# A change to a kernel

A Trainium2 kernel in Tile. Each change is traced through the code before it is run; then its result is given, and at the end why.

## The inputs

From the reference program:

~~~python
D_MODEL = 2048
BATCH = 1
SEQ = 256
DEPTH = 2
N_A = DEPTH // 2
N_B = DEPTH - N_A
N_HEADS = 16
HEAD_DIM = D_MODEL // N_HEADS
CONV_WIDTH = 3
D_FF = 4 * D_MODEL
BLOCK_Q = 128
NORM_EPS = 1e-6
kernel_name = "yoco_shortconv_stickbreaking_sandwich"
_drawn_inputs = setup_inputs
def setup_inputs(seed: int = 0) -> dict:
    key = jax.random.key(seed)
    ks = jax.random.split(key, 16)
    D = D_MODEL
    f32 = jnp.float32
    def nrm(k, shape, fan_in):
        return jax.random.normal(k, shape, f32) * (fan_in ** -0.5)
    def gain(k, shape):
        return 1.0 + 0.02 * jax.random.normal(k, shape, f32)
    return {
        "x": jax.random.normal(ks[0], (BATCH, SEQ, D), f32),
        "a_w_in": nrm(ks[1], (N_A, D, 3 * D), D),
        "a_conv_w": nrm(ks[2], (N_A, CONV_WIDTH, D), CONV_WIDTH),
        "a_w_out": nrm(ks[3], (N_A, D, D), D),
        "kv_norm_g": gain(ks[4], (D,)),
        "w_kv": nrm(ks[5], (D, 2 * D), D),
        "b_w_q": nrm(ks[6], (N_B, D, D), D),
        "b_w_o": nrm(ks[7], (N_B, D, D), D),
        "mix_pre_g": gain(ks[8], (DEPTH, D)),
        "mix_post_g": gain(ks[9], (DEPTH, D)),
        "mlp_pre_g": gain(ks[10], (DEPTH, D)),
        "mlp_post_g": gain(ks[11], (DEPTH, D)),
        "mlp_w_up": nrm(ks[12], (DEPTH, D, D_FF), D),
        "mlp_w_down": nrm(ks[13], (DEPTH, D_FF, D), D_FF),
    }
def setup_inputs(seed=0):
    import zlib
    import numpy as np
    out = dict(_drawn_inputs(seed))
    spreads = {}
    factors = {'kv_norm_g': 17.354, 'mix_post_g': 2.961, 'mlp_pre_g': 3.238, 'mlp_post_g': 3.686}
    for name, (base, spread) in spreads.items():
        noise = np.random.default_rng([zlib.crc32(name.encode()), seed]).standard_normal(out[name].shape)
        drawn = base * np.exp(spread * noise) if base else spread * noise
        out[name] = __import__('jax').numpy.asarray(drawn.astype(out[name].dtype))
    for name, factor in factors.items():
        out[name] = (out[name] * factor).astype(out[name].dtype)
    return out
~~~

## The kernel

This version passes the check below. Parts that the changes do not touch are left out, as marked.

~~~python
from heapq import heappop, heappush
import numpy as np
import concourse.bass as bass
import concourse.tile as tile
from concourse import mybir
from concourse._compat import with_exitstack
F32 = mybir.dt.float32
F32R = mybir.dt.float32r
AF = mybir.ActivationFunctionType
ALU = mybir.AluOpType
P = 128
D = 2048
T = 256
NB = T // P
KD = D // P
FF = 4 * D
NH = 16
EPS = 1e-6
LEAD = 6
CH = 8
CW = CH * P
HALF = CW // 2
EDGE = 4
OUT_EDGE = 6
LEAD_UP = 6
ALONE = 8
RING = 7
RAW = 5
AHEAD = 4
CALM = 12
UNIT = 1.36
TURNS = ((4.0, 5.5, 13.8, 19.5), (3.4, 6.0, 14.8, 21.0))
ROUNDS = (7.2, 15.4)
KV_FIRST = 1.3
KV_TURNS = ((6.0, 14.0, 19.0), (4.6, 7.4, 15.5, 20.5))
KV_LATE = (10.1, 12.5, 23.0)
SQUARES = 0.5
TILE_HIGH = 0.227
TILE_LOW = 0.12
FIRST = 2
WARM = 8
LATER = 7
STEPS = 8
NF = FF // STEPS // P
UP_BANK = 2
DOWN_BANKS = {(0, 0): 3, (0, 1): 4, (1, 0): 5, (1, 1): UP_BANK, 1: 6, 5: 7, 6: 0, 7: 1}
LAST_BANKS = [[6, 7], [0, 1]]
SEVEN = [((0, 1, 2, 3),) * 2] * (STEPS - 1) + [((0,), ())]
ORDER = ((0, 1, 2, 3), (1, 2, 3, 0))
IN_N = [j * KD + i for i in range(KD) for j in range(3)]
def lead_then_rows(ns, lead):
    return [(k, n) for k in range(KD) for n in ns[:lead]] + [(k, n) for n in ns[lead:] for k in range(KD)]
IN_LEAD = [(k, n) for k in range(KD) for n in IN_N[:LEAD]]
IN_TILES = IN_N[LEAD : 3 * KD // 2] + [2 * KD + i for i in range(KD // 2, KD)]
IN_UNITS = [("tile", i) for i in range(4)]
IN_UNITS += [unit for i in range(KD) for unit in (("pair", i), ("tile", 4 + i))]
IN_UNITS += [("tile", i) for i in range(4 + KD, len(IN_TILES))]
IN_AT = {unit: KD * LEAD // CH + 2 * i for i, unit in enumerate(IN_UNITS)}
IN_BANKS = [0, 1, 7] + [6] * (KD + 1) + [0, 1, 2, 0, 1, 3]
IN_PAIR_BANKS = {1: 0, (0, 0): 1, (0, 1): 2, 5: 3, 6: 4, 7: 5, (1, 0): 7}
TURN_BANKS = ((4, 5), (6, 7))
UP_FIRST = lead_then_rows(list(range(NF)), LEAD_UP)
UP_ORDER = lead_then_rows(list(range(NF)), 0)
def band_of(e, h):
    return 1 - (h + e) % 2
def step_chunks(e):
    return [
        (kind, c)
        for h in range(2) for i, m in enumerate(ORDER[h])
        for kind, c in [("up", 8 * h + 2 * i + t) for t in range(2)]
        + [("dn", band_of(e, h) * 8 + 2 * m + t) for t in range(2)]
    ]
G_KV, G_MIX1, G_C0, G_C1, G_C2 = range(5)
B_POST0, B_MLP0, B_MPOST0, B_POST1, B_MLP1, B_MPOST1 = range(6)
@with_exitstack
def trunk(ctx, tc, x, xT, vecs, rows, ws, out):
    nc = tc.nc
    ctx.enter_context(tc.manual_schedule(engines={mybir.EngineType.PE}))
    const = ctx.enter_context(tc.tile_pool(name="const", bufs=1))
    stat = ctx.enter_context(tc.tile_pool(name="stat", bufs=8))
    res = ctx.enter_context(tc.tile_pool(name="res", bufs=8))
    stream_x = ctx.enter_context(tc.tile_pool(name="h", bufs=NB))
    act = ctx.enter_context(tc.tile_pool(name="act", bufs=8))
    wpool = ctx.enter_context(tc.tile_pool(name="w", bufs=RAW))
    wsplit = ctx.enter_context(tc.tile_pool(name="ws", bufs=RING))
    psum = ctx.enter_context(tc.tile_pool(name="ps", bufs=1, space=bass.MemoryType.PSUM))
    gv = const.tile([P, 5, KD], F32, name="gv")
    def g(i, k):
        return gv[:, i, k : k + 1]
    ones = const.tile([P, P], F32, name="ones")
    nc.vector.memset(ones[:], 1.0)
    eps = const.tile([P, 1], F32, name="eps")
    nc.vector.memset(eps[:], EPS)
    def selected(pool, name, pattern, op, multiplier):
        t = pool.tile([P, P], F32, name=name)
        nc.gpsimd.affine_select(
            out=t[:], in_=ones[:], pattern=[[pattern, P]], compare_op=op,
            fill=0.0, base=0, channel_multiplier=multiplier,
        )
        return t
    ident = selected(const, "ident", 1, ALU.is_equal, -1)
    nc.scalar.preload_act_table_set("sqrt_and_others")
    def bank(i, name):
        return psum.tile([P, 512], F32, tag=f"b{i}", name=name)
    stream = []
    class Weights:
        def __init__(self, ap, gains=None):
            self.ap, self.gains = ap, gains
            self.base = len(stream)
            stream.extend((self, c) for c in range(ap.shape[0]))
    raw, parts, early = {}, {}, {}
# ... lines 112 to 115 left out
    def load_one():
        i = count["loaded"]
        if i >= len(stream):
            return
        w, c = stream[i]
        t = wpool.tile([P, CW], F32, tag="raw", name=f"raw{i}")
        n = HALF if i < FIRST else CW
        for a in range(0, CW, n):
            last_load[0] = nc.sync.dma_start(t[:, a : a + n], w.ap[c, :, a : a + n])
        raw[i] = t
        count["loaded"] += 1
    def pieces_of(i):
        w, c = stream[i]
        gains = w.gains(c) if w.gains else [None] * (4 if i < FIRST else 1)
        n = CW // len(gains)
        return [(slice(j * n, (j + 1) * n), gain) for j, gain in enumerate(gains)]
    def high_parts(i):
        while count["loaded"] <= i:
            load_one()
        hi = wsplit.tile([P, CW], F32R, tag="hi", name=f"whi{i}")
        lo = wsplit.tile([P, CW], F32R, tag="lo", name=f"wlo{i}")
        for j, (at, gain) in enumerate(pieces_of(i)):
            rounded = nc.scalar.activation(
                hi[:, at], raw[i][:, at], AF.Copy, scale=1.0 if gain is None else gain
            )
            if j < 2:
                early[i] = rounded
            if not count["apart"]:
                low_part(hi, lo, raw[i], at, gain)
        parts[i] = hi, lo
    def low_part(hi, lo, t, at, gain):
        if gain is None:
            nc.vector.tensor_tensor(lo[:, at], t[:, at], hi[:, at].bitcast(F32), op=ALU.subtract)
        else:
            nc.vector.scalar_tensor_tensor(
                lo[:, at], t[:, at], gain, hi[:, at].bitcast(F32), op0=ALU.mult, op1=ALU.subtract
            )
    def low_parts(until=None):
        while lows and (until is None or lows[0] <= until):
            i = lows.pop(0)
            for at, gain in pieces_of(i):
                low_part(*parts[i], raw[i], at, gain)
            raw.pop(i)
            load_one()
            if until is None:
                break
    def split_seven(i):
        while count["loaded"] <= i + 1:
            load_one()
        a, b = raw.pop(i), raw.pop(i + 1)
        sums = sevens[i].tile([P, 4, HALF], F32, tag="gpre", name="sums", bufs=1)
        t1, t2, t3, t4 = (sums[:, j, :] for j in range(4))
# ... lines 168 to 171 left out
        for name, src in (("a", b11), ("b", b[:]), ("t", sums[:, 0:2, :]), ("u", sums[:, 2:4, :])):
            n = 1 if name == "a" else 2
            src = src if n == 1 or name == "b" else src.rearrange("p a b -> p (a b)")
            hi = wsplit.tile([P, CW], F32R, tag="hi", name=f"whi{i}{name}")
            lo = wsplit.tile([P, CW], F32R, tag="lo", name=f"wlo{i}{name}")
            at = slice(0, n * HALF)
            nc.scalar.activation(hi[:, at], src, AF.Copy)
            low_part(hi, lo, src, at, None)
            factors += [(hi[:, j * HALF : (j + 1) * HALF], lo[:, j * HALF : (j + 1) * HALF]) for j in range(n)]
# ... lines 181 to 184 left out
    def split_one():
        i = count["split"]
        if i in sevens:
            split_seven(i)
            return
        high_parts(i)
        count["split"] += 1
        if count["apart"]:
            lows.append(i)
        else:
            raw.pop(i)
            load_one()
    def chunk(i, low=True):
        while count["split"] <= min(i + (AHEAD if i >= CALM else 2), len(stream) - 1, max(i, count["limit"])):
            split_one()
        if low:
            low_parts(i)
        return parts[i]
    def operand(name):
        return act.tile([P, 4, 2, NB, P], F32R, tag="x4", name=name)
    def part_of(xs, k, b, i):
        return xs[k // 4][:, k % 4, i, b, :]
    def split_tile(xs, k, src):
        hi, lo = xs[k // 4][:, k % 4, 0, :, :], xs[k // 4][:, k % 4, 1, :, :]
        src = src.rearrange("p (b t) -> p b t", b=NB)
        nc.scalar.activation(hi, src, AF.Copy)
        nc.vector.tensor_tensor(lo, src, hi.bitcast(F32), op=ALU.subtract)
    def transposed(src, to):
        for j in range(4):
            nc.tensor.transpose(to[:, j * P : (j + 1) * P], src[:, j * P : (j + 1) * P], ident[:])
        return to[:].rearrange("p (k t) -> p k t", k=4)
    def four_sums(to, a11, a21, a12, a22):
        s1, s2, s3, s4 = to
        for t, v, w, op in (
            (s1, a21, a22, ALU.add), (s2, s1, a11, ALU.subtract), (s3, a11, a21, ALU.subtract), (s4, a12, s2, ALU.subtract),
        ):
            nc.vector.tensor_tensor(t, v, w, op=op)
    def seven_products(x, sums, factors):
        b11, b21, b22, t1, t2, t3, t4 = factors
        s1, s2, s3, s4 = sums
        return (
            (1, x[0][0], b11), ((0, 0), x[1][0], b21), ((0, 1), s4, b22), (5, s1, t1), (6, s2, t2), (7, s3, t3),
            ((1, 0), x[1][1], t4),
        )
    def operand_from(src, x4, b, to):
        t = transposed(src, to)
        hi, lo = x4[:, :, 0, b, :], x4[:, :, 1, b, :]
        rounded = nc.scalar.activation(hi, t, AF.Copy)
        nc.vector.tensor_tensor(lo, t, hi.bitcast(F32), op=ALU.subtract)
        return rounded
    clock = {"us": 0.0, "seq": 0}
    due = []
    def at(delay, fn):
        heappush(due, (clock["us"] + delay, clock["seq"], fn))
        clock["seq"] += 1
    def spent(us):
        clock["us"] += us
        while due and due[0][0] <= clock["us"]:
            heappop(due)[2]()
    def allow(n):
        count["limit"] += n
        while count["split"] <= count["limit"]:
            split_one()
    class Group:
        def __init__(self, first, n, xs, banks, evict, ks=1):
            self.first, self.n, self.xs, self.banks, self.evict, self.ks = first, n, xs, banks, evict, ks
            self.ps = {}
            self.start = None
        def half(self, b, c, i):
            hi, lo = chunk(self.first + i)
            if (b, c) not in self.ps:
                self.ps[b, c] = bank(self.banks[b][c], f"acc{b}{c}")
            ps = self.ps[b, c]
            for k in range(self.ks):
                a = (k if self.ks == 2 else c) * HALF
                a = slice(a, a + HALF)
                xh, xl = (part_of(self.xs, i * self.ks + k, b, j) for j in range(2))
                nc.tensor.matmul(ps[:], xh, hi[:, a], start=i == 0 and k == 0, stop=False)
                nc.tensor.matmul(ps[:], xh, lo[:, a], start=False, stop=False)
                nc.tensor.matmul(ps[:], xl, hi[:, a], start=False, stop=i == self.n - 1 and k == self.ks - 1)
        def unit(self, b, i):
            for c in range(len(self.banks[b])):
                self.half(b, c, i)
            if i == self.n - 1:
                for c in range(len(self.banks[b])):
                    self.evict(b, c, self.ps.pop((b, c)))
            spent(UNIT)
        def both(self, i):
            for b in range(NB):
                self.unit(b, i)
        def last_units(self, b, edge):
            for c in range(2):
                for i in range(self.n - edge, self.n):
                    self.half(b, c, i)
                    if i == self.n - 1:
                        self.evict(b, c, self.ps.pop((b, c)))
                    spent(UNIT / 2)
# ... lines 282 to 297 left out
    def tbank():
        turned["i"] += 1
        return bank(turned["banks"][turned["i"] % 2], "tr")
    h = [None] * NB
    def piece(t, c):
        return t[:, c * 512 : (c + 1) * 512]
    def small(tag, cols=1, bufs=8):
        return stat.tile([P, cols], F32, tag=tag, name=tag, bufs=bufs)
    def inverse_root(total, bias, scale=1.0 / D):
        r = small("rstd")
        nc.scalar.activation(r[:], total, AF.Sqrt, bias=bias, scale=scale)
        nc.vector.reciprocal(r[:], r[:])
        return r
    class Norms:
        edge = EDGE
        def __init__(self, pool, gpost, gpre=None):
            self.pool, self.gpost, self.gpre = pool, gpost, gpre
            self.ss = [small("ss", 4) for _ in range(NB)]
            self.bias = [None] * NB
            self.mg = [[None] * 4 for _ in range(NB)]
            self.x4 = [None] * 4
            self.hs = [None] * NB
            self.r = [None] * NB
            self.u = {}
        def dump(self):
            return self.pool.tile([P, 512], F32, tag="sq", name="sq", bufs=1)
        def post(self, b, c, src, to, scale=None):
# ... lines 325 to 338 left out
        def add_up(self, b):
            t = self.bias[b] = small("bias")
            with tc.high_priority():
                nc.vector.tensor_tensor(t[:], self.ss[b][:, 0:1], self.ss[b][:, 1:2], op=ALU.add)
                nc.vector.tensor_tensor(t[:], t[:], self.ss[b][:, 2:3], op=ALU.add)
                nc.vector.tensor_scalar(t[:], t[:], 1.0 / D, EPS, op0=ALU.mult, op1=ALU.add)
        def gained(self, b, c, src, to, scale=None):
            with tc.high_priority():
                if scale is None:
                    nc.vector.tensor_tensor(to, src, piece(self.gpost, c), op=ALU.mult)
                else:
                    nc.vector.scalar_tensor_tensor(
                        to, src, scale, piece(self.gpost, c), op0=ALU.mult, op1=ALU.mult
                    )
            self.mg[b][c] = to
# ... lines 354 to 373 left out
        def second(self):
            allow(3)
            self.residual(1, 0)
            self.input(1, 0)
            self.residual(1, 1)
            at(TURNS[1][0] - 0.1, lambda: self.enter(1, 0))
            at(TURNS[1][0] - 0.05, lambda: self.input(1, 1))
            at(TURNS[1][0], low_parts)
            at(TURNS[1][0], lambda: allow(1))
            at(TURNS[1][1] - 0.1, lambda: self.enter(1, 1))
# ... lines 384 to 400 left out
        def over(self):
            low_parts(1 << 30)
            count["apart"] = False
            self.order.__exit__(None, None, None)
            for b in range(NB):
                at(SQUARES, lambda b=b: self.squares(b))
        def residual(self, b, c):
            with tc.high_priority():
                nc.vector.scalar_tensor_tensor(
                    piece(h[b], c), self.mg[b][c], self.r[b][:], piece(h[b], c), op0=ALU.mult, op1=ALU.add
                )
        def input(self, b, c):
            self.u[b, c] = piece(h[b], c)
            if self.gpre is not None:
                t = self.u[b, c] = self.pool.tile([P, 6 * P], F32, tag="hg", name="hg", bufs=5)[:, :512]
                with tc.high_priority():
                    nc.vector.tensor_tensor(t, piece(h[b], c), piece(self.gpre, c), op=ALU.mult)
        def enter(self, b, c):
            if self.x4[c] is None:
                self.x4[c] = operand("u4")
            with tc.high_priority():
                self.entered = operand_from(self.u.pop((b, c)), self.x4[c], b, tbank())
            if c == 2:
                self.square(b, 2)
                allow(1)
                low_parts()
        def square(self, b, c):
            nc.scalar.activation(
                self.dump()[:], piece(h[b], c), AF.Square, accum_out=self.hs[b][:, c : c + 1]
            )
        def begin(self):
            allow(0)
            count["apart"] = True
            self.order = tc.manual_schedule(engines={mybir.EngineType.DVE, mybir.EngineType.Activation})
            self.order.__enter__()
        def squares(self, b):
            s = self.hs[b]
            with tc.issue_after(self.entered.ins), tc.high_priority():
                if s is None:
                    s = self.hs[b] = small("hs", 4)
                    for c in range(3):
                        self.square(b, c)
                self.square(b, 3)
            nc.vector.tensor_tensor(s[:, 0:2], s[:, 0:2], s[:, 2:4], op=ALU.add)
            nc.vector.tensor_tensor(s[:, 0:1], s[:, 0:1], s[:, 1:2], op=ALU.add)
            self.hs[b] = inverse_root(s[:, 0:1], eps[:])
    class KeyNorms(Norms):
        def result_square(self, b, c, src, to, scale=None):
            with tc.high_priority():
                nc.scalar.activation(
                    self.dump()[:], src, AF.Square, scale=1.0 if scale is None else scale,
                    accum_out=self.ss[b][:, c : c + 1],
                )
        def root(self, b):
            with tc.high_priority():
                self.r[b] = inverse_root(self.ss[b][:, 3:4], self.bias[b][:])
            self.residual(b, 0)
            self.input(b, 0)
        def post(self, b, c, *what):
# ... lines 460 to 471 left out
            else:
                self.gained(*self.due.pop())
                self.add_up(1)
                self.root(1)
                low_parts()
                self.due.append(what)
                at(KV_TURNS[1][0], self.second)
                for i in range(1, 4):
# ... lines 480 to 483 left out
                for i in range(NB):
                    at(KV_LATE[2], lambda i=i: self.squares(i))
        def between(self, what):
            self.enter(0, 0)
            self.result_square(*what)
            self.residual(0, 1)
            self.input(0, 1)
            allow(1)
            self.due.append(what)
        def second(self):
            self.enter(1, 0)
            allow(1)
            for what in self.due:
                self.gained(*what)
            self.residual(1, 1)
            self.input(1, 1)
        def rest(self, c):
            for b in range(NB):
                self.residual(b, c)
                self.input(b, c)
        def turn(self, b, c):
            self.enter(b, c)
            if c == 1:
                low_parts()
                allow(1)
                if b:
                    self.rest(2)
        def enter(self, b, c):
            if self.x4[c] is None:
                self.x4[c] = operand("u4")
            with tc.high_priority():
                self.entered = operand_from(self.u.pop((b, c)), self.x4[c], b, tbank())
        def over(self):
            low_parts(1 << 30)
            count["apart"] = False
            count["limit"] = 1 << 30
            self.order.__exit__(None, None, None)
    class OutNorms(Norms):
        edge = OUT_EDGE
        def begin(self):
            self.order = tc.manual_schedule(engines={mybir.EngineType.DVE, mybir.EngineType.Activation})
            self.order.__enter__()
        def post(self, b, c, src, to, scale=None):
            t = self.pool.tile([P, 6 * P], F32, tag="hg", name="mgg", bufs=5)[:, :512] if c > 1 else to
            nc.scalar.activation(
                self.dump()[:], src, AF.Square, scale=1.0 if scale is None else scale,
                accum_out=self.ss[b][:, c : c + 1],
            )
            self.gained(b, c, src, t, scale)
# ... lines 533 to 536 left out
            elif c == 3:
                self.r[b] = inverse_root(self.ss[b][:, 3:4], self.bias[b][:])
                for i in range(3):
                    self.residual(b, i, [b * i % 2])
# ... lines 541 to 543 left out
        def residual(self, b, c, queues):
            n = 512 // len(queues)
            for i, q in enumerate(queues):
                a = slice(c * 512 + i * n, c * 512 + (i + 1) * n)
                nc.vector.scalar_tensor_tensor(
                    h[b][:, a], self.mg[b][c][:, i * n : (i + 1) * n], self.r[b][:], h[b][:, a],
                    op0=ALU.mult, op1=ALU.add,
                )
                (nc.scalar if q else nc.sync).dma_start(out[b * P : (b + 1) * P, a], h[b][:, a])
    def row(pool, i, tag):
        t = pool.tile([P, D], F32, tag=tag, name=tag, bufs=1)
        nc.gpsimd.dma_start(t[:], rows[i])
        return t
    def k_gains(i, tiles):
        return lambda c: [g(i, (c * tiles + j) % KD) for j in range(tiles)]
    W = {"in": Weights(ws["in"]), "out": Weights(ws["out"])}
    def mlp_weights(i):
        for step in range(STEPS + 1):
            W["mlp", i, step] = Weights(ws[f"mlp{i}{step}"])
    mlp_weights(0)
    W["v", 0] = Weights(ws["v0"], k_gains(G_KV, 1))
    for j in range(4):
        W["k", j] = Weights(ws[f"k{j}"], k_gains(G_KV, 2))
        W["q", j] = Weights(ws[f"q{j}"], k_gains(G_MIX1, 2))
    W["v", 1] = Weights(ws["v1"], k_gains(G_KV, 1))
    W["wo"] = Weights(ws["wo"])
    mlp_weights(1)
    def result():
        return res.tile([P, 512], F32, tag="mg", name="mg")[:]
    def convolution(tmp):
        rot = {"i": -1}
        def next_bank(name):
            rot["i"] += 1
            return bank(rot["i"] % 8, name)
        def tiny(tag, name=None, bufs=3, cols=T):
            return tmp.tile([P, cols], F32, tag=tag, name=name or tag, bufs=bufs)
        hpair = {}
        def load_x(q):
            if q < KD // 2:
                hpair[q] = res.tile([P, 2 * T], F32, tag="mg", name="x")[:]
                nc.sync.dma_start(hpair[q], xT[:, KD + q * 2 * T : KD + (q + 1) * 2 * T])
        gx = tmp.tile([P, KD + 2 * T], F32, tag="gx", name="gx", bufs=1)
        nc.sync.dma_start(gx[:], xT[:, : KD + 2 * T])
        hpair[0] = gx[:, KD:]
        for q in (1, 2):
            load_one()
            load_one()
            load_x(q)
        nc.sync.dma_start(gv[:], vecs.rearrange("p (g k) -> p g k", g=5))
        at_lead = {kn: i for i, kn in enumerate(IN_LEAD)}
        u = [operand("u4") for _ in range(4)]
        acc = tmp.tile([P, 2 * T], F32, tag="acc", name="acc", bufs=1)
        warm = bank(7, "warm")
        for _ in range(WARM):
            nc.tensor.matmul(warm[:, :P], ones[:], ones[:], start=True, stop=True)
        def mm(tiles, at, parts=(0, 1)):
            for part in parts:
                for ps, k, n in tiles:
                    i = at(k, n)
                    w = chunk(i // CH)[part][:, i % CH * P : (i % CH + 1) * P]
                    xs = u[k // 4][:, k % 4].rearrange("p a b t -> p (a b t)")
                    cols = T if part else 2 * T
                    nc.tensor.matmul(
                        ps[:, :cols], w, xs[:, :cols], start=k == 0 and part == parts[0],
                        stop=k == KD - 1 and part == parts[1], skip_group_check=parts[0] == 1,
                    )
        def combined(ps):
            b = tiny("half")
            nc.scalar.activation(b[:], ps[:, T:], AF.Copy)
            s = tiny("sum", bufs=LEAD + 2)
            nc.vector.tensor_tensor(s[:], ps[:, :T], b[:], op=ALU.add)
            return s
        def enter(k):
            x, gain = hpair[k // 2][:, k % 2 * T : (k % 2 + 1) * T].rearrange("p (b t) -> p b t", b=NB), gx[:, k : k + 1]
            hi, lo = u[k // 4][:, k % 4, 0, :, :], u[k // 4][:, k % 4, 1, :, :]
            entered[k] = nc.scalar.activation(hi, x, AF.Copy, scale=gain)
            nc.vector.scalar_tensor_tensor(lo, x, gain, hi.bitcast(F32), op0=ALU.mult, op1=ALU.subtract)
        entered = {}
        def squares(q, behind):
            sq = tmp.tile([P, 2 * T], F32, tag="sq", name="sq", bufs=1)
            with tc.issue_after(entered[behind].ins):
                nc.scalar.activation(sq[:], hpair[q], AF.Square)
            if q == 0:
                nc.vector.tensor_copy(acc[:], sq[:])
            else:
                nc.vector.tensor_tensor(acc[:], acc[:], sq[:], op=ALU.add)
        y = [None] * 4
        scale = {}
        mean = tmp.tile([P, P], F32, name="mean")
        nc.vector.memset(mean[:], 1.0 / D)
        def statistics():
            nc.vector.tensor_tensor(acc[:, :T], acc[:, :T], acc[:, T:], op=ALU.add)
            ps = bank(LEAD - 1, "ms")
            nc.tensor.matmul(ps[:, :T], mean[:], acc[:, :T], start=True, stop=True)
            r, r2 = tiny("rstd", bufs=1), tiny("rstd2", bufs=1)
            nc.scalar.activation(r[:], ps[:, :T], AF.Sqrt, bias=eps[:])
            nc.vector.reciprocal(r[:], r[:])
            nc.vector.tensor_tensor(r2[:], r[:], r[:], op=ALU.mult)
            scale["r"], scale["r2"] = r, r2
        def conv_tile(i, sx, sc, sb):
            nc.vector.tensor_tensor(sx[:], sx[:], sc[:], op=ALU.mult)
            convolved(i, [(sx[:], slice(0, T))], sb)
        def convolved(i, products, sb):
            v = tiny("v", bufs=2, cols=T + 2)
            nc.vector.memset(v[:, :2], 0.0)
            for src, at in products:
                nc.vector.tensor_tensor(v[:, 2 + at.start : 2 + at.stop], src, scale["r2"][:, at], op=ALU.mult)
            c = tiny("conv", bufs=2)
            nc.scalar.activation(c[:], v[:, 2:], AF.Copy, scale=g(G_C2, i))
            nc.vector.scalar_tensor_tensor(c[:], v[:, 1 : T + 1], g(G_C1, i), c[:], op0=ALU.mult, op1=ALU.add)
            nc.vector.scalar_tensor_tensor(c[:], v[:, :T], g(G_C0, i), c[:], op0=ALU.mult, op1=ALU.add)
            nc.vector.tensor_tensor(sb[:], sb[:], scale["r"][:], op=ALU.mult)
            nc.vector.tensor_tensor(sb[:], sb[:], c[:], op=ALU.mult)
            if y[i // 4] is None:
                y[i // 4] = operand("y4")
            split_tile(y, i, sb[:])
        pss = [next_bank("lead") for _ in range(LEAD)]
        for k in range(KD):
            if k % 2 == 0:
                load_x(k // 2 + 3)
            if k == 0:
                with tc.high_priority():
                    enter(0)
                chunk(0)
                with tc.issue_after(early[0].ins):
                    enter(1)
            elif k % 2 and k + 2 < KD:
                enter(k + 1)
                enter(k + 2)
            mm([(ps, k, n) for ps, n in zip(pss, IN_N[:LEAD])], lambda k, n: at_lead[k, n])
            if k % 2 and LATER <= k + 2 < KD:
                squares((k + 2 - LATER) // 2, k + 2)
        for q in range((KD + 1 - LATER) // 2, KD // 2):
            squares(q, KD - 1)
        lead = [combined(ps) for ps in pss]
        stores = [stream_x.tile([P, 4, 2, NB, P], F32R, tag="h", name="xsums") for _ in range(NB)]
        stores += [operand("xsums") for _ in range(2)]
        sums = []
        def sums_of_pair(q):
            a = tmp.tile([P, 2 * T], F32, tag="xa", name="xa", bufs=1)
            for j in range(2):
                nc.scalar.activation(
                    a[:, j * T : (j + 1) * T], hpair[q][:, j * T : (j + 1) * T], AF.Copy,
                    scale=gx[:, 2 * q + j : 2 * q + j + 1],
                )
            t = tmp.tile([P, 2, NB, P], F32, tag="xs", name="xs", bufs=1)
            four_sums([t[:, j // 2, j % 2, :] for j in range(4)], *(a[:, j * P : (j + 1) * P] for j in range(4)))
            hi, lo = (stores[q // 2][:, q % 2 * 2 : q % 2 * 2 + 2, j] for j in range(2))
            nc.scalar.activation(hi, t[:], AF.Copy)
            nc.vector.tensor_tensor(lo, t[:], hi.bitcast(F32), op=ALU.subtract)
            sums.append([[m[:, j // 2, j % 2, :] for m in (hi, lo)] for j in range(4)])
        group, results = {}, []
        def pair(i):
            q = i % (KD // 2)
            if q == 0:
                group.update((key, bank(n, "more" if key in (1, 5, 6, 7) else "acc")) for key, n in IN_PAIR_BANKS.items())
            x = [[[part_of(u, 2 * q + j, b, m) for m in range(2)] for b in range(NB)] for j in range(2)]
            for key, (xh, xl), (hi, lo) in seven_products(x, sums[q], chunk(IN_AT["pair", i])):
                nc.tensor.matmul(group[key][:], xh, hi, start=q == 0, stop=False)
                nc.tensor.matmul(group[key][:], xh, lo, start=False, stop=False)
                nc.tensor.matmul(group[key][:], xl, hi, start=False, stop=q == KD // 2 - 1)
            if q == KD // 2 - 1:
                r = {(b, c): result() for b in range(NB) for c in range(2)}
                with tc.high_priority():
                    nc.scalar.activation(r[0, 0], group[1][:], AF.Copy)
                    for to, a, ps in (
                        ((1, 1), (0, 0), 6), ((1, 0), (1, 1), 7), ((0, 1), (1, 1), 5), ((1, 1), (1, 0), 5),
                        ((0, 0), (0, 0), (0, 0)), ((0, 1), (0, 1), (0, 1)), ((1, 0), (1, 0), (1, 0)),
                    ):
                        nc.vector.tensor_tensor(r[to], r[a], group[ps][:], op=ALU.add)
                results.append(r)
        def gated():
            for c in range(2):
                for b in range(NB):
                    nc.vector.tensor_tensor(results[0][b, c], results[0][b, c], results[1][b, c], op=ALU.mult)
        def turn():
            for c in range(2):
                for b in range(NB):
                    to = bank(TURN_BANKS[c][b], "tr")
                    transposed(results[0][b, c], to)
                    for k in range(4):
                        late.setdefault(KD // 2 + 4 * c + k, []).append((to[:, k * P : (k + 1) * P], slice(b * P, (b + 1) * P)))
        for i in range(0, KD, 2):
            sevens[IN_AT["pair", i]] = sevens[IN_AT["pair", i + 1]] = tmp
        new, late, gates = [], {}, {}
        for kind, i in IN_UNITS:
            if kind == "pair":
                pair(i)
                continue
            if i < KD // 4:
                sums_of_pair(2 * i)
                sums_of_pair(2 * i + 1)
            at, n = IN_AT["tile", i], IN_TILES[i]
            ps = bank(IN_BANKS[i], "acc")
            behind = i < 4 or i >= KD + 4
            mm([(ps, k, n) for k in range(KD)], lambda k, n: at * CH + k, (1, 0) if behind and i % 2 == 0 else (0, 1))
            if not scale:
                statistics()
            s = combined(ps)
            if n >= 2 * KD + KD // 2:
                gates[n - 2 * KD] = s
            else:
                new.append(s)
                if lead and len(new) == 2:
                    conv_tile(LEAD // 3 - len(lead) // 3, *lead[:3])
                    del lead[:3]
                if len(new) == 3:
                    conv_tile(n - 2 * KD, *new)
                    new = []
            if i == KD + 3:
                gated()
            if i == KD + 5:
                turn()
                for b in range(NB):
                    h[b] = stream_x.tile([P, D], F32, tag="h", name="h")
                    nc.gpsimd.dma_start(h[b][:], x[b * P : (b + 1) * P, :])
            if late:
                for m in sorted(gates):
                    convolved(m, late[m], gates.pop(m))
        return y
    with tc.tile_pool(name="p_in", bufs=1, reuse_waits="tile") as tmp:
        y = convolution(tmp)
    def project(w, xs, n_groups, evict):
        groups = []
        for j in range(n_groups):
            banks = [[(4 * j + 2 * b + c) % 8 for c in range(2)] for b in range(NB)]
            groups.append(
                Group(w.base + j * KD, KD, xs, banks, lambda b, c, ps, j=j: evict(b, 2 * j + c, ps))
            )
        return groups
    def sublayer(norms):
        return lambda b, c, ps: norms.post(b, c, ps[:], result())
    def mlp(pool, i, before, after):
        u = before.x4
        part = [[None] * 4 for _ in range(NB)]
        held = {}
        scale = [None] * NB
        def two_parts(parts, src):
            hi, lo = parts
            nc.scalar.activation(hi, src, AF.Copy)
            nc.vector.tensor_tensor(lo, src, hi.bitcast(F32), op=ALU.subtract)
        class Hidden:
            def __init__(self, e):
                self.xs, self.sums = [None] * (NF // 4), {}
                first, second = SEVEN[e]
                self.pairs = [2 * m for m in first]
                self.apart = [2 * m for m in first if m not in second]
            def x(self, n, b):
                return [part_of(self.xs, n, b, j) for j in range(2)]
            def tile(self, n, ps, half):
                if n % 2 == 0:
                    held[n] = pool.tile([P, 2, T], F32, tag="s", name="s", bufs=2)
                both = held[n - n % 2]
                s = both[:, n % 2, :]
                with tc.high_priority():
                    nc.vector.tensor_tensor(s, ps[:, :T], half[:], op=ALU.add)
                nc.scalar.activation(s, s, AF.Relu)
                nc.scalar.activation(s, s, AF.Square)
                if self.xs[n // 4] is None:
                    self.xs[n // 4] = operand("hid4")
                if n - n % 2 in self.apart or n - n % 2 not in self.pairs:
                    split_tile(self.xs, n, s)
                if n % 2:
                    del held[n - 1]
                    if n - 1 in self.pairs:
                        self.sums[n - 1] = self.sums_of(n - 1, both)
            def sums_of(self, n, both):
# ... lines 811 to 815 left out
                for to, v, w, op in (
                    (s3, a11, a21, ALU.subtract), (s1, a21, a22, ALU.add),
                    (s2, s1, a11, ALU.subtract), (s4, a12, s2, ALU.subtract),
                ):
                    nc.vector.tensor_tensor(to, v, w, op=op)
                if apart:
                    one = pool.tile([P, 2, P], F32R, tag="d", name="sums", bufs=1)
# ... lines 823 to 828 left out
                more = pool.tile([P, 6 * P], F32R, tag="hg", name="sums", bufs=5)
# ... lines 830 to 833 left out
        def weight(part, first, m):
            return chunk(first + m // CH, part == 1)[part][:, m % CH * P : (m % CH + 1) * P]
        def high(first, m, k, n, number, b=None):
            if n not in pss:
                pss[n] = bank(number, "up")
            ps, x = pss[n][:].rearrange("p (a b t) -> p a b t", a=2, b=NB), u[k // 4][:, k % 4]
            if b is None:
                nc.tensor.matmul(ps, weight(0, first, m), x, start=k == 0, stop=False)
            else:
                nc.tensor.matmul(ps[:, :, b, :], weight(0, first, m), x[:, :, b, :], start=k == 0 and b == 0, stop=False)
            spent(TILE_HIGH if b is None else TILE_LOW)
        def low(first, m, k, n):
            x = u[k // 4][:, k % 4, 0].rearrange("p b t -> p (b t)")
            nc.tensor.matmul(pss[n][:, :T], weight(1, first, m), x, start=False, stop=k == KD - 1)
            spent(TILE_LOW)
        def finish(to, n):
            ps, half = pss.pop(n), pool.tile([P, T], F32, tag="half", name="half", bufs=2)
            with tc.high_priority():
                copied = nc.scalar.activation(half[:], ps[:, T:], AF.Copy)
            to.tile(n, ps, half)
            add_behind(copied)
        def add_behind(done):
            if adds:
                a, more = adds.pop(0)
                add = nc.gpsimd.dma_start(a, more, accum_op=ALU.add)
                tc.add_manual_dep(
                    add.ins, done.ins.name,
                    mybir.DependencyInfo(mybir.DependencyClass.Sync, mybir.DependencyReason.DATA), reason="spread",
                )
        def lead_up(to):
            first = W["mlp", i, 0].base
            place = {kn: m for m, kn in enumerate(UP_FIRST)}
            lead = list(range(LEAD_UP))
            alone = [(k, n) for k in range(ALONE) for n in lead]
            for b in range(NB):
                for k, n in sorted(alone, key=lambda kn: (kn[0] // 4, kn[1] // 3 if kn[0] < 4 else 0)):
# ... lines 870 to 872 left out
            for k in range(ALONE, KD):
                for n in lead:
                    high(first, place[k, n], k, n, n + 2)
                for n in lead:
                    low(first, place[k, n], k, n)
                    if k == KD - 1:
# ... lines 879 to 881 left out
        def whole_up(to, n, first, number):
            for k in range(KD):
                high(first, k, k, n, number)
            for k in range(KD):
                low(first, k, k, n)
            finish(to, n)
        def add(j, b, c, ps, last=False):
            r = part[b][2 * j + c]
            with tc.high_priority():
                if r is None:
                    r = part[b][2 * j + c] = result()
                    nc.scalar.activation(r, ps[:], AF.Copy)
                else:
                    nc.vector.tensor_tensor(r, r, ps[:], op=ALU.add)
            if last:
                after.post(b, 2 * j + c, r, r, scale[b][:])
        def add_later(j, p1, p5, p6, p7):
            t = pool.tile([P, 4, 512], F32, tag="gpost", name="more", bufs=1)
# ... lines 900 to 905 left out
            else:
                adds.append((r[1, 1], t5))
            for to, ps in evicted:
                nc.scalar.activation(to, ps[:], AF.Copy)
            adds.extend((
                (t6, t1), (r[0, 0], t1), (r[0, 1], t5), (r[1, 0], t7),
                (r[1, 1], t7), (r[0, 1], t6), (r[1, 0], t6), (r[1, 1], t6),
            ))
        def add_now(j, p1, p5, p6, p7):
            w = pool.tile([P, 4, 512], F32, tag="gpre", name="more", bufs=1)
            t, u2, u3, u4 = (w[:, m, :] for m in range(4))
            nc.scalar.activation(t, p1[:], AF.Copy)
            nc.vector.tensor_tensor(u2, t, p6[:], op=ALU.add)
            nc.vector.tensor_tensor(u3, u2, p7[:], op=ALU.add)
            nc.vector.tensor_tensor(u4, u2, p5[:], op=ALU.add)
            nc.vector.tensor_tensor(u2, u3, p5[:], op=ALU.add)
            rs = [part[b][2 * j + c] for b in range(NB) for c in range(2)]
            for r, v in zip(rs, (t, u4, u3, u2)):
                nc.vector.tensor_tensor(r, r, v, op=ALU.add)
        class Down:
            def __init__(self, j, plan):
                self.j, self.plan, self.ps = j, plan, {}
                sevens_at = [at for at in plan if at[1] in SEVEN[at[0]][at[2]]]
                whole_at = [at for at in plan if at not in sevens_at and at[0] == STEPS - 1]
                fifth_at = [at for at in plan if at not in whole_at]
                self.range = {
                    own: (ats[0], ats[-1])
                    for own, ats in (("sum", plan), ("more", sevens_at), ("fifth", fifth_at), ("whole", whole_at)) if ats
                }
            def products(self, key, own, at, factors):
                begin, end = self.range[own]
                if key not in self.ps:
                    self.ps[key] = bank(DOWN_BANKS[key], "acc" if own == "sum" else "more")
                for n, ((xh, xl), (hi, lo)) in enumerate(factors):
                    first, last = at == begin and n == 0, at == end and n == len(factors) - 1
                    nc.tensor.matmul(self.ps[key][:], xh, hi, start=first, stop=False)
                    nc.tensor.matmul(self.ps[key][:], xh, lo, start=False, stop=False)
                    self.done = nc.tensor.matmul(self.ps[key][:], xl, hi, start=False, stop=last)
            def pair(self, at, first, xs):
                e, m, _ = at
                seven = m in SEVEN[e][at[2]]
                (self.seven if seven else self.eight)(at, first, xs, 2 * m)
                if at == self.range["fifth"][1]:
                    ps = [self.ps.pop(n) for n in (1, 5, 6, 7)]
                    self.combine = lambda: (add_now if at[0] == STEPS - 1 else add_later)(self.j, *ps)
                    if at != self.plan[-1]:
# ... lines 952 to 959 left out
            def seven(self, at, first, xs, n):
                x = [[xs.x(n + j, b) for b in range(NB)] for j in range(2)]
                for key, a, w in seven_products(x, xs.sums[n], chunk(first)):
                    own = {1: "more", 5: "fifth", 6: "more", 7: "more"}.get(key, "sum")
                    self.products(key, own, at, [(a, w)])
                spent(3.5 * UNIT)
            def eight(self, at, first, xs, n):
                ws = [chunk(first + t) for t in range(2)]
                def products(key, own, x, c):
                    self.products(key, own, at, [
                        (x(t), [w[:, c * HALF : (c + 1) * HALF] for w in ws[t]]) for t in range(2)
                    ])
                products((0, 0), "sum", lambda t: xs.x(n + t, 0), 0)
                products((1, 0), "sum", lambda t: xs.x(n + t, 1), 0)
                products((0, 1), "sum", lambda t: xs.x(n + t, 0), 1)
                products((1, 1), "whole", lambda t: xs.x(n + t, 1), 1)
                spent(4 * UNIT)
# ... lines 977 to 1011 left out
    def sublayer_pool(name, post, pre):
        pool = tc.alloc_tile_pool(name=name, bufs=1, reuse_waits="tile")
        return pool, Norms(pool, row(pool, post, "gpost"), row(pool, pre, "gpre"))
# ... lines 1015 to 1023 left out
    held = {}
    rot = {"z": 0, "other": 0}
    def abank(name):
        kind = "z" if name == "z" else "other"
        rot[kind] += 1
        return bank((4 if kind == "z" else 6) + rot[kind] % 2, name)
    def temp(shape, tag, bufs, dt=F32):
        return held["pool"].tile(shape, dt, tag=tag, name=tag, bufs=bufs)
    def diagonal(x):
        return x.rearrange("p (a b) -> p a b", b=P)[:, 0:3:2, :]
    def table(name):
        tc.keep_in_program_order(nc.scalar.preload_act_table_set(name))
# ... lines 1036 to 1081 left out
    def mixed(hds):
        for hd in hds:
            a = logs.pop(hd)[1]
            ot = abank("o")
            hs = slice(hd % 4 * P, (hd % 4 + 1) * P)
            nc.tensor.matmul(ot[:, :T], v[0][hd // 4][:, hs], a[:, :T], start=True, stop=False)
            nc.tensor.matmul(ot[:, P:T], v[1][hd // 4][:, hs], a[:, T:], start=False, stop=True)
            if o[hd // 4] is None:
                o[hd // 4] = operand("o4")
            split_tile(o, hd, ot[:, :T])
    def pair(p):
        return (2 * p, 2 * p + 1)
    def keep_v(b, c, ps):
        v[b][c] = result()
        with tc.high_priority():
            if c % 2 == 0:
                nc.scalar.activation(v[b][c], ps[:], AF.Copy, scale=kv.hs[b][:])
            else:
                nc.vector.tensor_scalar(v[b][c], ps[:], kv.hs[b][:], None, op0=ALU.mult)
    def heads_of(j, to, scale, banks, then=None):
        def evict(b, c, ps):
            t = temp([P, 512], "tk", 1)
            nc.scalar.activation(t[:], ps[:], AF.Copy, scale=scale(b))
            if b == 0:
                to[j] = temp([P, 4, T], "kT" if to is kT else "qT", 2 if to is kT else 1)
            def turn():
                to_bank = abank("tr") if then and j == 3 else bank(banks[b][0], "tr")
                nc.vector.tensor_copy(to[j][:, :, b * P : (b + 1) * P], transposed(t, to_bank))
            at(3.0, turn)
            if b == 1 and then:
                then()
# ... lines 1113 to 1115 left out
        def mix(p):
            if p < NH // 4:
                mixed(pair(p))
        def each(delay, fn, p):
            for i, hd in enumerate(pair(p)):
                at(delay + 1.9 * i, lambda hd=hd: fn((hd,)))
# ... lines 1122 to 1139 left out
    def to_attention():
        pool0.release()
        pool = held["pool"] = tc.alloc_tile_pool(name="p_att", bufs=1, reuse_waits="tile")
        causal = selected(pool, "causal", 1, ALU.is_gt, -1)
        held["causal"] = causal[:].unsqueeze(1).to_broadcast([P, 2, P])
        for name, t in (("later", selected(pool, "later", -1, ALU.is_gt, 1)), ("ones", ones)):
            r = held[name] = pool.tile([P, P], F32R, name=f"{name}_r")
            nc.vector.tensor_copy(r[:], t[:])
        for b in range(NB):
            r = held["rq", b] = small("rq")
            nc.vector.tensor_scalar(r[:], kv.hs[b][:], float(P) ** -0.5, None, op0=ALU.mult)
    def into_mlp1():
        turned["banks"] = [0, 1]
        held["pool"].release()
        held["pool1"], held["mix1"] = sublayer_pool("p_mlp1", B_POST1, B_MLP1)
    def values(j):
        banks = [[0, 1], [2, 3]] if j else [[4, 5], [6, 7]]
        return Group(W["v", j].base, KD, kv.x4, banks, lambda b, c, ps: keep_v(b, 2 * j + c, ps))
    class Late:
        edge = EDGE
        def begin(self):
            held["mix1"].begin()
    groups = [values(0)]
    for j in range(4):
        for i, (name, to, scale) in enumerate((
            ("k", kT, lambda b: kv.hs[b][:]), ("q", qT, lambda b: held["rq", b][:]),
        )):
# ... lines 1167 to 1177 left out
def columns(v):
    return v.reshape(KD, P).T
def tiled(w, order):
    k, n = w.shape
    t = w.reshape(k // P, P, n // P, P).transpose(0, 2, 1, 3)
    ks, ns = zip(*order)
    t = t[list(ks), list(ns)]
    return np.ascontiguousarray(
        t.reshape(len(order) // CH, CH, P, P).transpose(0, 2, 1, 3).reshape(len(order) // CH, P, CW)
    )
def banded(w, cols=CW):
    k, n = w.shape
    m = CW // cols
    t = w.reshape(k // (P * m), m, P, n // cols, cols).transpose(3, 0, 2, 1, 4)
    return np.ascontiguousarray(t.reshape(-1, P, CW))
def kernel(**inputs):
# ... lines 1194 to 1236 left out
    ap = {
        k: nc.dram_tensor(k, v.shape, _mybir.dt.from_np(v.dtype), kind="ExternalInput").ap()
        for k, v in arrays.items()
    }
    out = nc.dram_tensor("out", (T, D), _mybir.dt.float32, kind="ExternalOutput").ap()
# ... lines 1242 to 1246 left out
~~~

## The check

Each version is built for the chip and then run in the instruction-level simulator with its race detector on. The run must end, and the outputs must be finite and agree with the reference within bounds. A version can fail by a data race, a semaphore race, a deadlock, NaN or inf, wrong values, a read of memory that it has not written, or a refusal by the build. The simulator fills memory that was never written with NaN and refuses most reads of bytes that still belong to an earlier tile. Tile gives a tile its slot at its first write; tiles of one tag take their slots in the order in which the code first writes them, while other ready work may be reordered; a deadlock over slots is found when the kernel is built. The race detector takes semaphore waits and drains, with what follows from them, as order. Queue order serves between TensorE's matmuls and transposes, except in the row-tile case below; on another engine it does not order a compute instruction's write after an earlier compute instruction's read, whatever the distance. It also counts as data races, when nothing orders them, two engines on one PSUM bank and 32-partition quadrant, reads included; two matmuls from different row tiles of one tiling mode into one bank and quadrant; and two Pool instructions in which different Q7 cores both read or both write the same 16 partitions, the cores being counted from each operand's start partition. A wait on an engine's compute instruction covers its earlier compute instructions. Most reads of SBUF or PSUM bytes last written under another tensor's name are refused, padding included.

## Change 1, to the kernel above

~~~diff
--- before.py
+++ after.py
@@ -39,7 +39,6 @@
 TILE_LOW = 0.12
 FIRST = 2
 WARM = 8
-LATER = 7
 STEPS = 8
 NF = FF // STEPS // P
 UP_BANK = 2
@@ -592,7 +591,6 @@
         nc.sync.dma_start(gv[:], vecs.rearrange("p (g k) -> p g k", g=5))
         at_lead = {kn: i for i, kn in enumerate(IN_LEAD)}
         u = [operand("u4") for _ in range(4)]
-        acc = tmp.tile([P, 2 * T], F32, tag="acc", name="acc", bufs=1)
         warm = bank(7, "warm")
         for _ in range(WARM):
             nc.tensor.matmul(warm[:, :P], ones[:], ones[:], start=True, stop=True)
@@ -607,10 +605,12 @@
                         ps[:, :cols], w, xs[:, :cols], start=k == 0 and part == parts[0],
                         stop=k == KD - 1 and part == parts[1], skip_group_check=parts[0] == 1,
                     )
-        def combined(ps):
+        def combined(ps, then=None):
             b = tiny("half")
-            nc.scalar.activation(b[:], ps[:, T:], AF.Copy)
-            s = tiny("sum", bufs=LEAD + 2)
+            copied = nc.scalar.activation(b[:], ps[:, T:], AF.Copy)
+            if then:
+                then(copied)
+            s = tiny("sum", bufs=LEAD + 5)
             nc.vector.tensor_tensor(s[:], ps[:, :T], b[:], op=ALU.add)
             return s
         def enter(k):
@@ -619,26 +619,33 @@
             entered[k] = nc.scalar.activation(hi, x, AF.Copy, scale=gain)
             nc.vector.scalar_tensor_tensor(lo, x, gain, hi.bitcast(F32), op0=ALU.mult, op1=ALU.subtract)
         entered = {}
-        def squares(q, behind):
-            sq = tmp.tile([P, 2 * T], F32, tag="sq", name="sq", bufs=1)
-            with tc.issue_after(entered[behind].ins):
-                nc.scalar.activation(sq[:], hpair[q], AF.Square)
-            if q == 0:
-                nc.vector.tensor_copy(acc[:], sq[:])
-            else:
-                nc.vector.tensor_tensor(acc[:], acc[:], sq[:], op=ALU.add)
         y = [None] * 4
         scale = {}
-        mean = tmp.tile([P, P], F32, name="mean")
-        nc.vector.memset(mean[:], 1.0 / D)
+        xrows = []
+        def load_rows(behind):
+            for b in range(NB):
+                t = act.tile([P, D], F32, tag="x4", name="xrows")
+                load = nc.gpsimd.dma_start(t[:], x[b * P : (b + 1) * P, :])
+                tc.add_manual_dep(
+                    load.ins, behind.ins.name,
+                    mybir.DependencyInfo(mybir.DependencyClass.Sync, mybir.DependencyReason.DATA), reason="later",
+                )
+                xrows.append(t)
         def statistics():
-            nc.vector.tensor_tensor(acc[:, :T], acc[:, :T], acc[:, T:], op=ALU.add)
-            ps = bank(LEAD - 1, "ms")
-            nc.tensor.matmul(ps[:, :T], mean[:], acc[:, :T], start=True, stop=True)
+            ps = bank(IN_BANKS[4], "ms")
+            for b, t in enumerate(xrows):
+                ss = small("ss", 4)
+                for c in range(2):
+                    a = slice(c * D // 2, (c + 1) * D // 2)
+                    nc.scalar.activation(t[:, a], t[:, a], AF.Square, accum_out=ss[:, c : c + 1])
+                nc.vector.tensor_tensor(ss[:, 0:1], ss[:, 0:1], ss[:, 1:2], op=ALU.add)
+                r = inverse_root(ss[:, 0:1], eps[:])
+                only = tmp.tile([P, P], F32, tag="only", name="only", bufs=2)
+                nc.vector.tensor_scalar(only[:], ident[:], r[:], None, op0=ALU.mult)
+                nc.tensor.matmul(ps[:, b * P : (b + 1) * P], ones[:], only[:], start=True, stop=True)
             r, r2 = tiny("rstd", bufs=1), tiny("rstd2", bufs=1)
-            nc.scalar.activation(r[:], ps[:, :T], AF.Sqrt, bias=eps[:])
-            nc.vector.reciprocal(r[:], r[:])
-            nc.vector.tensor_tensor(r2[:], r[:], r[:], op=ALU.mult)
+            nc.scalar.activation(r[:], ps[:, :T], AF.Copy)
+            nc.scalar.activation(r2[:], ps[:, :T], AF.Square)
             scale["r"], scale["r2"] = r, r2
         def conv_tile(i, sx, sc, sb):
             nc.vector.tensor_tensor(sx[:], sx[:], sc[:], op=ALU.mult)
@@ -671,11 +678,8 @@
                 enter(k + 1)
                 enter(k + 2)
             mm([(ps, k, n) for ps, n in zip(pss, IN_N[:LEAD])], lambda k, n: at_lead[k, n])
-            if k % 2 and LATER <= k + 2 < KD:
-                squares((k + 2 - LATER) // 2, k + 2)
-        for q in range((KD + 1 - LATER) // 2, KD // 2):
-            squares(q, KD - 1)
         lead = [combined(ps) for ps in pss]
+        waiting = [(i, *lead[3 * i : 3 * i + 3]) for i in range(LEAD // 3)]
         stores = [stream_x.tile([P, 4, 2, NB, P], F32R, tag="h", name="xsums") for _ in range(NB)]
         stores += [operand("xsums") for _ in range(2)]
         sums = []
@@ -737,19 +741,18 @@
             ps = bank(IN_BANKS[i], "acc")
             behind = i < 4 or i >= KD + 4
             mm([(ps, k, n) for k in range(KD)], lambda k, n: at * CH + k, (1, 0) if behind and i % 2 == 0 else (0, 1))
-            if not scale:
+            s = combined(ps, load_rows if i == 0 else None)
+            if i == 4:
                 statistics()
-            s = combined(ps)
             if n >= 2 * KD + KD // 2:
                 gates[n - 2 * KD] = s
             else:
                 new.append(s)
-                if lead and len(new) == 2:
-                    conv_tile(LEAD // 3 - len(lead) // 3, *lead[:3])
-                    del lead[:3]
                 if len(new) == 3:
-                    conv_tile(n - 2 * KD, *new)
+                    waiting.append((n - 2 * KD, *new))
                     new = []
+                if scale and waiting:
+                    conv_tile(*waiting.pop(0))
             if i == KD + 3:
                 gated()
             if i == KD + 5:
~~~

### Trace

1. The hunks in order.
 - `LATER` is removed.
 - The `acc` tile (2 KiB) leaves `tmp`.
 - `combined` gains a `then` hook on its ACT copy, and tag `sum` goes from 8 to 11 slots.
 - `squares` and the `mean` tile go. `load_rows` brings two `[P, D]` tiles of tag `x4` in through the Pool DMA queue.
 - `statistics` is rewritten. It uses PSUM bank `IN_BANKS[4]`, stat tags `ss` and `rstd`, and a new tag `only`.
 - The calls of `squares` go, and a list `waiting` holds the lead triples.
 - In the unit loop, rows are loaded at i == 0, statistics run at i == 4 after `combined`, and one queued conv tile runs per tile unit.

2. Removed names. `acc` and `mean` were read only in `squares` and the old `statistics`, and `LATER` only in the deleted loops. `entered` is still filled by `enter`, but no printed line of `convolution` reads it. The `issue_after` edge vanished with the activation it held, and it protected no bytes. The `hpair` tiles are still read by `sums_of_pair`, which Tile tracks. No printed reader is left without its data.

3. Slots of `x4` (8, `act` bufs=8). An operand is 4·2·2·128·4 = 8192 B and `[P, D]` F32 is 2048·4 = 8192 B, so the slot size stays. First writes in code order:
 - `u[0..3]`, 4 slots.
 - `xrows` twice at i = 0, giving 6.
 - `stores[2]` at i = 2 (q = 4), giving 7.
 - `stores[3]` at i = 3 (q = 6), giving 8.
 - `y[0]` at i = 4, the ninth.
 
 Can `y[0]` get a slot? The last accesses of `xrows` are the two Squares per block inside `statistics()`, which is called before `conv_tile(*waiting.pop(0))`. Those Squares need only the row DMAs, so `y[0]` takes one of these slots. `y[1]` begins with conv tile 4 and takes the other.
 
 `y[2]` begins at i = 21, when `late` is filled. `u` is still live there, because tiles run to i = 25. `stores[2]` and `stores[3]` were last read in pair 15, before tile 20 in PE order, so `y[2]` and `y[3]` take those. No cycle over slots.

4. The load's dependency. `tc.add_manual_dep(load.ins, behind.ins.name, ...)` makes the load wait for tile 0's `half` copy. That copy needs tile 0's matmuls, which need `u`, weights and bank 0 (freed by `lead`'s `combined`). None of these needs `xrows`. The argument order is that of `add_behind`. The name `x` in `load_rows` is the trunk parameter: `convolution` itself assigns no `x`, only the nested `enter` and `pair` do. The slices `x[b * P : (b + 1) * P, :]` are those of the later `h` load. This closes.

5. Slots of `sum` (11). Lead gives 6, and tiles 0 to 3 give 10.
 - Tile 4's `combined` gives 11, before any conv tile. Exactly 11 fit.
 - Conv 0 then frees 3, leaving 8.
 - i = 5: 9, triple 3 appended, conv 1 leaves 6.
 - i = 6: 7, conv 2 leaves 4.
 - i = 7: 5, conv 3 leaves 2.
 - i = 8: 3, conv 4 leaves 0.
 
 From there each triple drains when complete. At i = 17 triple 7 is appended and popped, so nothing remains when the gate tiles start at i = 18. Gate sums 18 to 21 hold 4. No starvation.

6. Indices of triples. `IN_N` runs i, 16+i, 32+i. Lead holds i = 0 and 1, matching `(i, *lead[3 * i : 3 * i + 3])`. Tiles 0 to 2 are n = 2, 18, 34, and the append happens at n = 34, giving 2. Order (sx, sc, sb) is unchanged. Conv tiles run 0 to 7 in order, so `y[0]` and `y[1]` are filled properly.

7. PSUM. `IN_BANKS[3..19]` are 6, so "ms" is in bank 6. Pair banks are 0, 1, 2, 3, 4, 5 and 7, so bank 6 is free of a live group. Bank 6's tenants are tile 3, tile 4, ms, tile 5. The statistics call follows `combined(ps)`, so tile 4's readers (ACT copy, DVE add) are already traced and ms waits for both. Tile 5's matmuls wait for the Copy and Square out of ms. Those depend on ms matmuls earlier in PE order, so the manual PE order has no loop.

8. Does the second matmul into ms harm the first? Block 0 writes columns 0:128 with `start=True, stop=True`, and block 1 writes 128:256 likewise. The Trainium skill's page on PSUM states that the flag clears bits over the whole bank and not data, and neither block accumulates later. Block 0's values survive.

9. Values of the statistics. Each Square half sums 1024 elements into `ss[:, c]`. DVE adds columns 0 and 1, and columns 2 and 3 are neither written nor read. `inverse_root` gives 1/sqrt(total/2048 + eps), with `scale=1.0 / D` its default. `only` is ident times r per row. With `ones` as stationary, out[m, n] is the sum over k of only[k, n], which is r[n] on every partition. Columns b·128 + t match the `p (b t)` token layout. Copy gives r and Square gives r². The old code computed the same mean from raw `hpair`. Whether `xT` holds exactly transposed `x` sits in omitted lines of `kernel`, though the norm is over x in either reading and the gain is applied separately from `gx`. No wrong factor shows.

10. Operand legality. In-place Square on SBUF F32 is a same-address elementwise read and write. `tensor_scalar` has an fp32 `[P, 1]` pointer scalar, and all starts are partition 0. The fp32 matmul takes fp32 on both sides and its output is fp32. ACT reads of PSUM are allowed. DMA goes DRAM to SBUF. Nothing on Pool touches PSUM. `ident` and `ones` are written at the top of `trunk`.

11. Orders on one engine. `t[:, a]`, `ss`, `r` and `only` are all tile accesses, so Tile's tracking places waits for ACT→DVE, DVE→ACT and DVE→PE. `rstd` in `tmp` and `rstd` in `stat` belong to different pools. `ss` gets two more early tenants out of 8 slots, dead long before the sandwich norms fill theirs. ACT and DVE are not under a manual schedule here, so work that is ready (weight splits) is not pinned behind the row DMAs.

12. Is any reader of `scale` early? `conv_tile` runs only under `if scale and waiting`, and `late` starts at i = 21. `scale` is set at i = 4. This closes.

13. Space in `tmp`: out go 2048 (acc) + 2048 (sq) + 512 (mean) = 4608 B; in come 3·1024 (sum) + 2·512 (only) = 4096 B. The pool shrinks by 512 B, and `act` and `stat` keep their sizes.

14. Weighing. The riskiest new access is the pair of `xrows` tiles filling `x4` to exactly 8 before `y[0]`, alongside `sum` filled to exactly 11. The first closes because `statistics()` precedes the first `conv_tile`, the second through `bufs=LEAD + 5`. Bank 6 closes, with `combined` before the statistics. No fault was found, so the forecast is a pass, with a small remainder for the omitted lines.

Verdict before the run: it passes the check (chance of passing: 90 in 100).

### Result

The version passed the check. It also gave the right result on a Trainium2 chip.

## Why change 1 passed

A near version deadlocked:

~~~text
DeadlockException: Deadlock detected!
Tile v_1134 (needed by I-1135, InstMemset from kernel.py::655) is waiting for a slot of tag 'v' (without tag= or offset=, a tile's tag is its name) of pool 'p_in' (bufs=2); all of that tag's slots are held by v_1027, v_919.
Tile h_2581 (needed by I-2582, InstDMACopy from kernel.py::762) is waiting for a slot of tag 'h' (without tag= or offset=, a tile's tag is its name) of pool 'h' (bufs=2); all of that tag's slots are held by xsums_482, xsums_483.
[cut]
~~~

From that version to this one:

~~~diff
--- before.py
+++ after.py
@@ -633,5 +633,5 @@
                 xrows.append(t)
         def statistics():
-            ps = bank(LEAD - 1, "ms")
+            ps = bank(IN_BANKS[4], "ms")
             for b, t in enumerate(xrows):
                 ss = small("ss", 4)
~~~

The easiest place to break was the bank of the new `ms` tile. `statistics()` now runs at tile 4, after pair 0 has opened its groups. `IN_PAIR_BANKS` puts those in banks 0, 1, 2, 3, 4, 5 and 7, and they stay open until pair 7 evicts them. `IN_BANKS[4]` is 6, the one bank outside that set. `combined(ps)` precedes the call, so bank 6's earlier tenant, tile 4's accumulator, already has its readers.

The near version used `bank(LEAD - 1, "ms")`, bank 5, which key 7 holds (`7: 5`). That tile could get its slot only after pair 7, but PE is under `manual_schedule`, and the `ms` matmuls stand before pair 1's. Each waits for the other.

The printed part of the message names the consequences, not the bank. `v_919` and `v_1027` likely wait for `scale["r2"]`, read out of `ms`, so a third `v` finds no slot. `xsums_482` and `xsums_483` still have readers in pairs after pair 0, which never run, so `h` finds none. The one differing line ties them to bank 5.

The deciding rule comes from the code and the check's slot rule: a one-slot tag must be free before a matmul fixed ahead of its holder's last use. The version was also right on the chip.

The trace in hindsight. The forecast was right. Step 7 decided it: it lists the pair banks and finds bank 6 outside them, with tile 4's readers traced first. Step 14 ranks the slots of `x4` and `sum` above this bank and closes it by the order of `combined` alone; the choice of a bank outside the pair banks, which the differing line makes, stands only in step 7.

Step 3 is false in a detail: "`stores[2]` and `stores[3]` were last read in pair 15". `stores[q // 2]` gives `stores[2]` to q = 4 and 5, last read in pair 13; only `stores[3]` lasts to pair 15. Its conclusion stands.

Step 9 left open whether `xT` holds transposed `x`, in omitted lines of `kernel`; the pass settles that the statistics agree within the check's bounds.

To carry over. When a computation moves into the span of open PSUM accumulation groups under a manual PE order, list the banks those groups hold at the new place and check that its bank is outside them and that its previous tenant's readers do not wait for it or for matmuls behind it.
